# A change to a kernel

A Trainium2 kernel in Tile. Each change is traced through the code before it is run; then its result is given, and at the end why.

## The inputs

From the reference program:

~~~python
D_MODEL = 1024
BATCH = 1
SEQ = 1024
DEPTH = 1
NSA_HEADS = 8
NSA_KV_GROUPS = 2
NSA_HEAD_DIM = 64
NSA_HPG = NSA_HEADS // NSA_KV_GROUPS
CMP_BLOCK = 32
CMP_STRIDE = 16
CMP_HIDDEN = 2 * NSA_HEAD_DIM
SEL_BLOCK = 64
SEL_TOP_N = 8
SEL_QBLK = 64
WINDOW = 512
WIN_QBLK = 128
ROPE_THETA = 500000.0
ROPE_DIM = NSA_HEAD_DIM // 4
GDN_HEADS = 4
GDN_HEAD_DIM = 128
GDN_CONV = 4
GDN_CHUNK = 64
NSA_WIDTH = NSA_HEADS * NSA_HEAD_DIM
NSA_KV_WIDTH = NSA_KV_GROUPS * NSA_HEAD_DIM
GDN_WIDTH = GDN_HEADS * GDN_HEAD_DIM
MIX_WIDTH = NSA_WIDTH + GDN_WIDTH
D_FF = ((8 * D_MODEL + 3 * 256 - 1) // (3 * 256)) * 256
OFF_NSA_KV = NSA_WIDTH
OFF_NSA_GATE = OFF_NSA_KV + 6 * NSA_KV_WIDTH
OFF_GDN_QKV = OFF_NSA_GATE + 3 * NSA_HEADS
OFF_GDN_Z = OFF_GDN_QKV + 3 * GDN_WIDTH
OFF_GDN_B = OFF_GDN_Z + GDN_WIDTH
OFF_GDN_A = OFF_GDN_B + GDN_HEADS
IN_WIDTH = OFF_GDN_A + GDN_HEADS
SPLIT_POINTS = (OFF_NSA_KV, OFF_NSA_GATE, OFF_GDN_QKV, OFF_GDN_Z, OFF_GDN_B, OFF_GDN_A)
def setup_inputs(seed: int = 0) -> dict:
    key = jax.random.key(seed)
    ks = jax.random.split(key, 20)
    f32 = jnp.float32
    L = DEPTH
    def nrm(k, shape, scale):
        return jax.random.normal(k, shape, f32) * scale
    x = nrm(ks[0], (BATCH, SEQ, D_MODEL), 1.0)
    positions = jnp.tile(jnp.arange(SEQ, dtype=jnp.int32)[None, :], (BATCH, 1))
    norm1_g = 1.0 + nrm(ks[1], (L, D_MODEL), 0.02)
    w_in = nrm(ks[2], (L, D_MODEL, IN_WIDTH), D_MODEL ** -0.5)
    cmp_pos = nrm(ks[3], (L, 2, CMP_BLOCK, NSA_HEAD_DIM), 0.1)
    cmp_w1 = nrm(ks[4], (L, 2, CMP_BLOCK * NSA_HEAD_DIM, CMP_HIDDEN), (CMP_BLOCK * NSA_HEAD_DIM) ** -0.5)
    cmp_w2 = nrm(ks[5], (L, 2, CMP_HIDDEN, NSA_HEAD_DIM), CMP_HIDDEN ** -0.5)
    nsa_norm_g = 1.0 + nrm(ks[6], (L, NSA_WIDTH), 0.02)
    gdn_conv_w = nrm(ks[7], (L, GDN_CONV, 3 * GDN_WIDTH), GDN_CONV ** -0.5)
    gdn_a_log = jnp.log(jax.random.uniform(ks[8], (L, GDN_HEADS), f32, 1.0, 16.0))
    dt = jnp.exp(jax.random.uniform(ks[9], (L, GDN_HEADS), f32, math.log(1e-3), math.log(1e-1)))
    gdn_dt_bias = dt + jnp.log(-jnp.expm1(-dt))
    gdn_norm_g = 1.0 + nrm(ks[10], (L, GDN_HEAD_DIM), 0.02)
    w_out = nrm(ks[11], (L, MIX_WIDTH, D_MODEL), MIX_WIDTH ** -0.5)
    norm2_g = 1.0 + nrm(ks[12], (L, D_MODEL), 0.02)
    w_gate = nrm(ks[13], (L, D_MODEL, D_FF), D_MODEL ** -0.5)
    w_up = nrm(ks[14], (L, D_MODEL, D_FF), D_MODEL ** -0.5)
    w_down = nrm(ks[15], (L, D_FF, D_MODEL), D_FF ** -0.5)
    final_g = 1.0 + nrm(ks[16], (D_MODEL,), 0.02)
    return {"x": x, "positions": positions, "norm1_g": norm1_g, "w_in": w_in, "cmp_pos": cmp_pos,
            "cmp_w1": cmp_w1, "cmp_w2": cmp_w2, "nsa_norm_g": nsa_norm_g, "gdn_conv_w": gdn_conv_w,
            "gdn_a_log": gdn_a_log, "gdn_dt_bias": gdn_dt_bias, "gdn_norm_g": gdn_norm_g, "w_out": w_out,
            "norm2_g": norm2_g, "w_gate": w_gate, "w_up": w_up, "w_down": w_down, "final_g": final_g}
def setup_inputs(seed=0):
    import zlib
    import numpy as np
    out = dict(_drawn_inputs(seed))
    spreads = {}
    factors = {'nsa_norm_g': 4.494, 'gdn_norm_g': 7.026, 'norm2_g': 4.784, 'final_g': 2.857}
    for name, (base, spread) in spreads.items():
        noise = np.random.default_rng([zlib.crc32(name.encode()), seed]).standard_normal(out[name].shape)
        drawn = base * np.exp(spread * noise) if base else spread * noise
        out[name] = __import__('jax').numpy.asarray(drawn.astype(out[name].dtype))
    for name, factor in factors.items():
        out[name] = (out[name] * factor).astype(out[name].dtype)
    return out
~~~

## The kernel

This version passes the check below. Parts that the changes do not touch are left out, as marked.

~~~python
import math
from contextlib import ExitStack
import numpy as np
import concourse.bass as bass
import concourse.tile as tile
from concourse import mybir
from concourse._compat import with_exitstack
F32 = mybir.dt.float32
F32R = mybir.dt.float32r
I32 = mybir.dt.int32
AF = mybir.ActivationFunctionType
ALU = mybir.AluOpType
AX = mybir.AxisListType
PSUM = bass.MemoryType.PSUM
DRAM = bass.MemoryType.DRAM
P = 128
T = 1024
D = 1024
NT = T // P
KD = D // P
F = 2816
NF = F // P
NCMP = 63
EPS = 1e-6
NEG = -1e30
BIG = 1e9
TOKW = (288, 256, 256, 256, 256, 256, 256)
TOKO = tuple(int(v) for v in np.cumsum((0,) + TOKW))
INVF = (1.0, 0.1939227432012558, 0.03760603070259094, 0.007292664609849453,
        0.0014142135623842478, 0.00027424818836152554, 5.3182957344688475e-05,
        1.0313385246263351e-05)
CST = {}
def _constants():
    cols = []
    def add(name, a):
        a = np.ascontiguousarray(np.broadcast_to(a, (P, a.shape[-1])), dtype=np.float32)
        CST[name] = (sum(c.shape[1] for c in cols), a.shape[1])
        cols.append(a)
# ... lines 39 to 49 left out
    ms, as_ = [], []
# ... lines 51 to 61 left out
CONST = _constants()
VEC = {"g1": (0, 8), "g2": (8, 8), "gf": (16, 8), "nsag": (24, 4), "conv": (28, 48),
       "gdng": (76, 1), "alog": (77, 4), "dtb": (81, 4)}
NVEC = 85
@with_exitstack
def hybrid_block(ctx, tc, xT, xN, pos, cst_d, vec_d, w_tok, w_gdn, cw1, cw2, cpos, w_out, w_gu, w_dn, out):
    nc = tc.nc
    uid = [0]
    def nm(s):
        uid[0] += 1
        return f"{s}_{uid[0]}"
    def mk(pool, shape, tag, dtype=F32, bufs=1):
        return pool.tile(list(shape), dtype, name=nm(tag), tag=tag, bufs=bufs)
    def pool(name, side=None, space=None):
        st = ExitStack()
        kw = {} if space is None else {"space": space}
        p_ = st.enter_context(tc.tile_pool(name=name, bufs=1, side=side, reuse_waits="tile", **kw))
        return p_, st
    def f32(ap):
        return ap.bitcast(F32)
    def bc(ap, shape):
        return ap.to_broadcast(list(shape))
    def flat(ap):
        return ap.rearrange("p h t -> p (h t)")
    def h4(ap):
        return ap.rearrange("p (h t) -> p h t", h=4)
    mm = nc.tensor.matmul
    tpose = nc.tensor.transpose
    act = nc.scalar.activation
    dma = nc.sync.dma_start
    V = nc.vector
    G = nc.gpsimd
    def split3(ps, lhs, rhs, first, last):
        (lh, ll), (rh, rl) = lhs, rhs
        mm(ps, lhsT=lh, rhs=rh, start=first, stop=False)
        mm(ps, lhsT=lh, rhs=rl, start=False, stop=False)
        mm(ps, lhsT=ll, rhs=rh, start=False, stop=last)
    dr = ctx.enter_context(tc.tile_pool(name="dr", bufs=1, space=DRAM))
    def dram(shape, tag):
        return mk(dr, shape, tag)
    HS = 16512
# ... lines 103 to 113 left out
    def chunk_view(d, c):
        return d[c * 4:(c + 1) * 4, 0:P * P].rearrange("h (s t) -> s h t", t=P)
    def diag_view(d):
        return bass.AP(tensor=d.tensor, offset=d.offset, ap=[[HS // 4, P], [P, 32], [1, 32]])
    pc = ctx.enter_context(tc.tile_pool(name="pc", bufs=1))
# ... lines 119 to 121 left out
    def C(name):
        o, w = CST[name]
        return cst[:, o:o + w]
    def VC(name):
        o, w = VEC[name]
        return vec[:, o:o + w]
    ident = C("ident")
    lowr = mk(pc, [P, P], "lowr", F32R)
    ones = mk(pc, [P, P], "ones")
# ... lines 131 to 143 left out
    pw, pw_x = pool("pw")
    def wprep(src, K, w, lo=None, tag="w", bufs=2, pl=None, rawbufs=3):
        pl = pl or pw
        wt = mk(pl, [P, 2, K, w], tag, F32R, bufs)
        step = max(1, 512 // w)
        for k0 in range(0, K, step):
            n = min(step, K - k0)
            raw = mk(pl, [P, n, w], "wraw", F32, rawbufs)
            dma(raw, src[:, k0:k0 + n, :])
            act(out=wt[:, 0, k0:k0 + n, :], in_=raw, func=AF.Copy)
            (lo or G).tensor_tensor(out=wt[:, 1, k0:k0 + n, :], in0=raw,
                                    in1=f32(wt[:, 0, k0:k0 + n, :]), op=ALU.subtract)
        return wt
    def tok_src(c):
        return w_tok[:, KD * TOKO[c]:KD * TOKO[c + 1]].rearrange("p (k w) -> p k w", k=KD)
    def proj_tok(c, evac, bank, wt=None):
        w = TOKW[c]
        wt = wt if wt is not None else wprep(tok_src(c), KD, w)
        for i in range(NT):
            ps = bank("mm")
            ts_ = slice(i * P, (i + 1) * P)
            for k in range(KD):
                split3(ps[:, :w], (xh[:, k, ts_], xl[:, k, ts_]), (wt[:, 0, k, :], wt[:, 1, k, :]),
                       k == 0, k == KD - 1)
            evac(i, ps[:, :w])
    p1, p1_x = pool("p1")
    psa, psa_x = pool("psa", space=PSUM)
    def banka(tag):
        return mk(psa, [P, 512], tag, F32, {"mm": 6, "b": 2}[tag])
# ... lines 173 to 179 left out
        V.tensor_tensor(out=w0[:, 1, k, :], in0=raw, in1=f32(w0[:, 0, k, :]), op=ALU.subtract)
        for hf in range(2):
# ... lines 182 to 186 left out
    def evac_z(c):
        def f(i, ps):
            zt = mk(p1, [P, 256], "zt", F32, 3)
            act(out=zt, in_=ps[:, :256], func=AF.Copy)
            dma(zD[i, :, c * 256:(c + 1) * 256], zt)
            if c == 0:
                V.tensor_copy(sm[:, i, :], ps[:, 256:288])
        return f
# ... lines 195 to 202 left out
    G.tensor_tensor(out=rstd1, in0=ssx, in1=C("mhalf")[:, :NT], op=ALU.pow)
    for hf in range(2):
        ps = banka("b")
# ... lines 206 to 209 left out
    V.tensor_tensor(out=sm, in0=sm, in1=bc(rstd1.unsqueeze(2), [P, NT, 32]), op=ALU.mult)
# ... lines 211 to 216 left out
    V.tensor_tensor(out=ang, in0=bc(posf.unsqueeze(2), [P, NT, 8]), in1=bc(C("invf").unsqueeze(1), [P, NT, 8]),
                    op=ALU.mult)
    MAGIC = 1.5 * 2.0 ** 23
# ... lines 220 to 222 left out
    V.tensor_scalar(nn, nn, MAGIC, None, op0=ALU.subtract)
    V.tensor_scalar(nh, nn, 1.0 / 2048.0, MAGIC, op0=ALU.mult, op1=ALU.add)
    V.tensor_scalar(nh, nh, MAGIC, 2048.0, op0=ALU.subtract, op1=ALU.mult)
    V.tensor_tensor(out=nn, in0=nn, in1=nh, op=ALU.subtract)
    def cut(v, bits):
        m, e = math.frexp(v)
        return math.ldexp(math.floor(m * 2 ** bits), e - bits)
    rest = 2.0 * math.pi
    for step in range(4):
# ... lines 232 to 239 left out
    V.scalar_tensor_tensor(out=nn, in0=nn, scalar=-2.0, in1=nn, op0=ALU.mult, op1=ALU.mult)
    for o in (0, 8):
        V.tensor_scalar(cs16[:, :, o:o + 8], nn, 1.0, None, op0=ALU.add)
    def rope(q3, i, H):
        t1 = mk(pw, [P, H, 16], "rp1", F32, 2)
        t2 = mk(pw, [P, H, 16], "rp2", F32, 2)
        G.tensor_tensor(out=t1, in0=q3[:, :, 0:16], in1=bc(cs16[:, i, :].unsqueeze(1), [P, H, 16]), op=ALU.mult)
        G.tensor_tensor(out=t2[:, :, 0:8], in0=q3[:, :, 8:16], in1=bc(sn16[:, i, 0:8].unsqueeze(1), [P, H, 8]),
                        op=ALU.mult)
        G.tensor_tensor(out=t2[:, :, 8:16], in0=q3[:, :, 0:8], in1=bc(sn16[:, i, 8:16].unsqueeze(1), [P, H, 8]),
                        op=ALU.mult)
        G.tensor_tensor(out=q3[:, :, 0:16], in0=t1, in1=t2, op=ALU.add)
# ... lines 252 to 254 left out
    def evac_cmp(i, ps):
        ck = cks[i] = mk(p1, [P, 256], "ck", F32, 8)
        act(out=ck, in_=ps, func=AF.Copy, scale=rstd1[:, i:i + 1])
        rope(ck[:, 0:128].rearrange("p (h d) -> p h d", d=64), i, 2)
# ... lines 259 to 295 left out
        V.scalar_tensor_tensor(out=y, in0=th, scalar=1.0, in1=y, op0=ALU.add, op1=ALU.mult)
# ... lines 297 to 325 left out
    def bank(tag):
        return mk(pps, [P, 512], tag, F32, {"mm": 2, "a": 3, "b": 2, "c": 1}[tag])
    pg, pg_x = pool("pg")
    def gdn_proj(ft):
        wt = wprep(w_gdn[:, ft], KD, P, tag="w")
        prev = None
        for hf in range(2):
# ... lines 333 to 357 left out
    def sv(o):
        return sm[:, :, o:o + 4]
    def small(tag, pl=None):
        return mk(pl or pgs, [P, NT, 4], tag)
    act(out=gate, in_=sm[:, :, 0:24], func=AF.Tanh, scale=0.5)
    V.tensor_scalar(gate, gate, 0.5, 0.5, op0=ALU.mult, op1=ALU.add)
    beta = small("beta")
    act(out=beta, in_=sv(24), func=AF.Tanh, scale=0.5)
    V.tensor_scalar(beta, beta, 0.5, 0.5, op0=ALU.mult, op1=ALU.add)
    gx = small("gx")
    V.tensor_tensor(out=gx, in0=sv(28), in1=bc(VC("dtb").unsqueeze(1), [P, NT, 4]), op=ALU.add)
    ge = small("ge")
    V.tensor_scalar(ge, gx, -1.0, None, op0=ALU.mult)
    V.tensor_tensor(out=ge, in0=ge, in1=gx, op=ALU.min)
    act(out=ge, in_=ge, func=AF.Exp)
    gs = small("gs")
    V.tensor_scalar(gs, ge, 2.0, None, op0=ALU.add)
    V.reciprocal(gs, gs)
    V.tensor_tensor(out=gs, in0=gs, in1=ge, op=ALU.mult)
    V.tensor_tensor(out=ge, in0=gs, in1=gs, op=ALU.mult)
# ... lines 378 to 380 left out
        V.tensor_tensor(out=gp, in0=gp, in1=ge, op=ALU.mult)
        V.tensor_scalar(gp, gp, 2.0 / kk, None, op0=ALU.add)
    V.tensor_tensor(out=gp, in0=gp, in1=gs, op=ALU.mult)
    V.scalar_tensor_tensor(out=gp, in0=gx, scalar=0.0, in1=gp, op0=ALU.max, op1=ALU.add)
# ... lines 385 to 387 left out
    V.scalar_tensor_tensor(out=gg, in0=gp, scalar=-1.0, in1=bc(ea.unsqueeze(1), [P, NT, 4]),
                           op0=ALU.mult, op1=ALU.mult)
# ... lines 390 to 392 left out
    V.tensor_tensor(out=glo, in0=gg, in1=f32(ghi), op=ALU.subtract)
    ps = bank("c")
    g2 = gg.rearrange("p c h -> p (c h)")
# ... lines 396 to 408 left out
    fk = small("fk")
    def load_qk(pl, c):
        qk = mk(pl, [P, 2, 4, P], "qk", F32, 2)
        dma(qk, gD[0:8, :, c * P:(c + 1) * P].rearrange("(a h) p t -> p a h t", a=2))
        return qk
    for c in range(NT):
# ... lines 415 to 423 left out
        G.tensor_tensor(out=rk[:, c, :], in0=ssk[:, c, :], in1=C("mhalf")[:, 0:4], op=ALU.pow)
        V.tensor_tensor(out=fb[:, c, :], in0=rk[:, c, :], in1=beta[:, c, :], op=ALU.mult)
        cs_ = mk(pg, [P, 4], "cs", F32, 2)
        V.tensor_tensor(out=cs_, in0=rk[:, c, :], in1=fb[:, c, :], op=ALU.mult)
# ... lines 428 to 433 left out
        E = mk(pg, [P, 4, P], "E", F32, 2)
# ... lines 435 to 449 left out
        G.affine_select(ga, ga, pattern=[[0, 4], [1, P]], compare_op=ALU.is_gt, fill=0.0, base=0,
                        channel_multiplier=-1)
        dma(chunk_view(gaD, c), ga)
        G.affine_select(gq, gq, pattern=[[0, 4], [1, P]], compare_op=ALU.is_ge, fill=0.0, base=0,
                        channel_multiplier=-1)
        dma(gqD[c], gq)
    V.tensor_scalar(ssq, ssq, 4.0 * EPS, None, op0=ALU.add)
    V.scalar_tensor_tensor(out=fv, in0=ssk, scalar=0.5, in1=rk, op0=ALU.mult, op1=ALU.mult)
    V.tensor_tensor(out=fk, in0=edl, in1=rk, op=ALU.mult)
# ... lines 459 to 469 left out
        V.tensor_tensor(out=tv, in0=bc(xi[:, 0:r + 1, r:r + 1], [P, r + 1, n]),
                        in1=bc(bd[:, r:r + 1, r + 1:32], [P, r + 1, n]), op=ALU.mult)
        V.tensor_tensor(out=xi[:, 0:r + 1, r + 1:32], in0=xi[:, 0:r + 1, r + 1:32], in1=tv, op=ALU.subtract)
    dma(diag_view(uD), xi)
    xt = mk(pg, [P, 32, 32], "bd")
# ... lines 475 to 482 left out
    S = mk(ph, [P, 4, P], "S", F32, 2)
    G.memset(S, 0.0)
    def four(ps, lhs, rhs):
        for h in range(4):
            mm(ps[:, h * P:(h + 1) * P], lhsT=lhs(h), rhs=rhs(h), start=True, stop=True)
    def pt4(tag, bufs=1):
        return mk(ph, [P, 4, P], tag, F32, bufs)
    def inv_chunk(c):
# ... lines 491 to 504 left out
        t1 = pt4("t1")
        V.tensor_tensor(out=flat(t1), in0=flat(t0), in1=p_, op=ALU.subtract)
        p_ = bank("a")
        four(p_, lambda h: n1[:, h, :], lambda h: u0[:, h, :])
        u1 = pt4("u1")
        V.tensor_tensor(out=flat(u1), in0=flat(u0), in1=p_, op=ALU.subtract)
        p_ = bank("a")
        four(p_, lambda h: b2[:, h, :], lambda h: t1[:, h, :])
        n2 = pt4("n1", 2)
        act(out=flat(n2), in_=p_, func=AF.Copy)
        p_ = bank("a")
        four(p_, lambda h: n2[:, h, :], lambda h: u1[:, h, :])
        u2 = pt4("u2", 2)
        V.tensor_tensor(out=flat(u2), in0=flat(u1), in1=p_, op=ALU.subtract)
        return u2
    def scan_chunk(c, u2, S):
        cs = slice(c * P, (c + 1) * P)
        qk = load_qk(ph, c)
        vT = pt4("vT")
        dma(vT, gD[8:12, :, cs].rearrange("h p t -> p h t"))
        pt = bank("b")
        for h in range(4):
            tpose(pt[:, h * P:(h + 1) * P], vT[:, h, :], ident)
        vt = pt4("vt")
        for h in range(4):
            act(out=vt[:, h, :], in_=pt[:, h * P:(h + 1) * P], func=AF.Copy, scale=fv[:, c, h:h + 1])
        ks = pt4("ks")
        if c < NT - 1:
            pt = bank("b")
            for h in range(4):
                tpose(pt[:, h * P:(h + 1) * P], qk[:, 1, h, :], ident)
            for h in range(4):
                act(out=ks[:, h, :], in_=pt[:, h * P:(h + 1) * P], func=AF.Copy, scale=fk[:, c, h:h + 1])
        p_ = bank("a")
        four(p_, lambda h: qk[:, 1, h, :], lambda h: S[:, h, :])
        X = pt4("X")
# ... lines 541 to 546 left out
        for h in range(4):
            act(out=vn[:, h, :], in_=p_[:, h * P:(h + 1) * P], func=AF.Copy, scale=fb[:, c, h:h + 1])
        Sn = None
        if c < NT - 1:
# ... lines 551 to 559 left out
        for h in range(4):
            act(out=o[:, h, :], in_=p_[:, h * P:(h + 1) * P], func=AF.Copy, scale=egc[:, c, h:h + 1])
        gq = pt4("gq")
        dma(gq, gqD[c])
        p_ = bank("a")
        four(p_, lambda h: gq[:, h, :], lambda h: vn[:, h, :])
        V.tensor_tensor(out=flat(o), in0=flat(o), in1=p_, op=ALU.add)
        sq = pt4("sq")
        act(out=flat(sq), in_=flat(o), func=AF.Square)
        so = mk(ph, [P, 2, 4], "so", F32, 2)
        V.tensor_reduce(out=so[:, 0, :], in_=sq, axis=AX.X, op=ALU.add)
        V.tensor_scalar(so[:, 0, :], so[:, 0, :], 4.0 / P, None, op0=ALU.mult)
        V.scalar_tensor_tensor(out=so[:, 0, :], in0=ssq[:, c, :], scalar=4.0 * EPS * P, in1=so[:, 0, :],
                               op0=ALU.mult, op1=ALU.add)
        G.tensor_tensor(out=so[:, 1, :], in0=so[:, 0, :], in1=C("mhalf")[:, 0:4], op=ALU.pow)
        V.tensor_scalar(so[:, 1, :], so[:, 1, :], rstd1[:, c:c + 1], None, op0=ALU.mult)
        zt = mk(ph, [P, 512], "zt", F32, 1)
# ... lines 577 to 579 left out
        th = mk(ph, [P, 512], "zth", F32, 1)
        act(out=th, in_=zt, func=AF.Tanh, scale=hr)
        V.scalar_tensor_tensor(out=zt, in0=th, scalar=1.0, in1=zt, op0=ALU.add, op1=ALU.mult)
        on = pt4("on")
# ... lines 584 to 587 left out
        for h in range(4):
            tpose(pt[:, h * P:(h + 1) * P], on[:, h, :], ident)
        mg = mk(ph, [P, 2, 512], "mg", F32R, 1)
        act(out=mg[:, 0], in_=pt, func=AF.Copy, scale=VC("gdng"))
        V.scalar_tensor_tensor(out=mg[:, 1], in0=pt, scalar=VC("gdng"), in1=f32(mg[:, 0]),
                               op0=ALU.mult, op1=ALU.subtract)
        for a in range(2):
            dma(mgD[:, a, :, cs], f32(mg[:, a]).rearrange("p (h t) -> p h t", h=4))
        return Sn
    u2 = inv_chunk(0)
    for c in range(NT):
        nxt = inv_chunk(c + 1) if c < NT - 1 else None
        S = scan_chunk(c, u2, S)
        u2 = nxt
    def evac_k(i, ps):
        kt = mk(pw, [P, 256], "kst", F32, 2)
        act(out=kt, in_=ps, func=AF.Copy, scale=rstd1[:, i:i + 1])
        rope(kt.rearrange("p (h d) -> p h d", d=64), i, 4)
        dma(kD[i], kt)
    def evac_v(i, ps):
        vt = mk(pw, [P, 4, P], "vst", F32R, 2)
        p4 = ps.rearrange("p (h d) -> p h d", d=64)
        act(out=vt[:, :, 0:64], in_=p4, func=AF.Copy, scale=rstd1[:, i:i + 1])
        V.scalar_tensor_tensor(out=vt[:, :, 64:128], in0=p4, scalar=rstd1[:, i:i + 1], in1=f32(vt[:, :, 0:64]),
                               op0=ALU.mult, op1=ALU.subtract)
        dma(vD[i], f32(vt).rearrange("p h d -> p (h d)"))
    def evac_q(g):
        def f(i, ps):
            qt = mk(pw, [P, 256], "kst", F32, 2)
            act(out=qt, in_=ps, func=AF.Copy, scale=rstd1[:, i:i + 1])
            rope(qt.rearrange("p (h d) -> p h d", d=64), i, 4)
            dma(qD[g, i], qt)
        return f
    ph_x.close()
    pgs_x.close()
    pk, pk_x = pool("pk", side="right")
    KSs = [mk(pk, [P, 2, T], f"kss{a}", F32R) for a in range(2)]
    KSw = [mk(pk, [P, 2, NT, 192], f"ksw{a}", F32R) for a in range(2)]
    for a, kc in ((0, kch), (1, kcl)):
        for g in range(2):
            G.tensor_scalar(KSw[a][:, g, :, P:192], bc(f32(kc)[:, g, :].unsqueeze(1), [P, NT, 64]), 1.0, 1.0,
                            op0=ALU.mult, op1=ALU.mult)
    def keys(i):
        ts_ = slice(i * P, (i + 1) * P)
        kt = mk(pk, [P, 256], "kt", F32, 2)
        dma(kt, kD[i])
        k2 = mk(pk, [P, 2, 4, 2, 64], "k2", F32, 1)
        src = bc(kt.rearrange("p (s d) -> p s d", d=64).unsqueeze(2), [P, 4, 2, 64])
        act(out=k2[:, 0].bitcast(F32R), in_=src, func=AF.Copy)
        V.tensor_tensor(out=k2[:, 1], in0=src, in1=k2[:, 0], op=ALU.subtract)
        for a in range(2):
            pt = bank("b")
            for s in range(4):
                tpose(pt[:, s * P:(s + 1) * P], k2[:, a, s].rearrange("p a d -> p (a d)"), ident)
            pv = pt.rearrange("p (b g t) -> p b g t", b=2, g=2)
            act(out=KSs[a][:, :, ts_], in_=pv[:, 0], func=AF.Copy)
            V.tensor_copy(KSw[a][:, :, i, 0:P], pv[:, 1])
    def prep_q(i, g):
# ... lines 646 to 649 left out
        act(out=qh[:, :, 0, :].bitcast(F32R), in_=q3, func=AF.Copy)
        (V if i < 1 else G).tensor_tensor(out=qh[:, :, 1, :], in0=q3, in1=qh[:, :, 0, :], op=ALU.subtract)
        pt = bank("b")
        for h in range(4):
            tpose(pt[:, h * P:(h + 1) * P], qh[:, h].rearrange("p a d -> p (a d)"), ident)
        QS = mk(pk, [P, 4, P], "QS", F32R, 2)
        act(out=flat(QS), in_=pt, func=AF.Copy)
        return QS
    us = [dict(i=i, g=g) for i in range(NT) for g in range(2)]
# ... lines 659 to 665 left out
    proj_tok(4, evac_v, bank)
    pw_x.close()
    px_x.close()
    pmx, pmx_x = pool("pmx")
    mn = mk(pmx, [P, 4, T], "mn")
    nms = mk(pmx, [P, 2, NT], "nms")
    pn, pn_x = pool("pn")
    psx.close()
    pps3, ps3x = pool("pps3", space=PSUM)
    def bank(tag):
        return mk(pps3, [P, 512], tag, F32, {"mm": 1, "a": 3, "b": 3, "c": 1}[tag])
    VS = mk(pn, [P, NT, 4, P], "vs", F32R)
    for i in range(NT):
        dma(f32(VS[:, i]).rearrange("p h d -> p (h d)"), vD[i])
    def slc_pieces(i):
        n = P * (i + 1)
        k = -(-n // 512)
        return [(j * n // k, (j + 1) * n // k) for j in range(k)]
    caus = C("caus")
    far = C("far")
    def scores(u):
        i, g, QS = u["i"], u["g"], u["QS"]
        rs = mk(pn, [P, 3, 4], "rs", F32, 2)
        gr = mk(pn, [P, 3, 4], "gr", F32, 2)
        mx = mk(pn, [P, 4, 8], "mx", F32, 2)
        gts = gate[:, i, g * 12:(g + 1) * 12].rearrange("p (h b) -> p b h", b=3)
        PC = mk(pn, [P, 4, 68], "PC", F32, 2)
# ... lines 693 to 699 left out
        for h in range(4):
            hp, hh = divmod(h, 2)
            if hh == 0:
                Pw[hp] = mk(pn, [P, 2, 640], "Pw", F32, 4)
            pr = Pw[hp][:, hh]
            first = 3e38
            if hh == 0:
                s2 = bank("a")
            o = hh * 192
            for a in range(2):
                mm(s2[:, o:o + 192], lhsT=QS[:, h, :], rhs=KSw[a][:, g, i, :], start=(a == 0), stop=(a == 1))
            V.tensor_tensor_reduce(out=PC[:, h, 1:65], in0=s2[:, o + P:o + 192], in1=C("cmpm")[:, i * 64:(i + 1) * 64],
                                   scale=-0.125, scalar=3e38, op0=ALU.add, op1=ALU.min, accum_out=mx[:, h, 2:3])
            act(out=PC[:, h, 1:65], in_=PC[:, h, 1:65], func=AF.Exp, scale=-1.0, bias=mx[:, h, 2:3],
                accum_out=rs[:, 0, h:h + 1])
            if np_:
# ... lines 716 to 719 left out
                V.tensor_tensor_reduce(out=pr[:, 0:np_ * P], in0=s1[:, 0:np_ * P],
                                       in1=far if np_ == 4 else far[:, P:P + np_ * P], scale=-0.125, scalar=3e38,
                                       op0=ALU.add, op1=ALU.min, accum_out=mx[:, h, 0:1])
                first = mx[:, h, 0:1]
            V.tensor_tensor_reduce(out=pr[:, np_ * P:nw], in0=s2[:, o:o + P], in1=caus, scale=-0.125, scalar=first,
                                   op0=ALU.add, op1=ALU.min, accum_out=mx[:, h, 1:2])
            act(out=pr[:, 0:nw], in_=pr[:, 0:nw], func=AF.Exp, scale=-1.0, bias=mx[:, h, 1:2],
                accum_out=rs[:, 2, h:h + 1])
            yield 0.5 + 0.13 * (np_ + 1)
        V.reciprocal(gr[:, 0, :], rs[:, 0, :])
        V.reciprocal(gr[:, 2, :], rs[:, 2, :])
        V.tensor_tensor(out=gr[:, 2, :], in0=gr[:, 2, :], in1=gts[:, 2, :], op=ALU.mult)
# ... lines 732 to 734 left out
        if i >= 4:
            V.tensor_tensor(out=PC[:, :, 1:65], in0=PC[:, :, 1:65], in1=bc(gr[:, 0, :].unsqueeze(2), [P, 4, 64]),
                            op=ALU.mult)
            sc = mk(pn, [P, 3, 16], "sc", F32, 2)
            win = bass.AP(tensor=PC.tensor, offset=PC.offset, ap=[list(PC.ap[0]), [4, 16], [1, 5], [68, 4]])
            V.tensor_reduce(out=sc[:, 0, :], in_=win, axis=AX.XY, op=ALU.add)
# ... lines 741 to 744 left out
            V.match_replace(out=sc[:, 2, :], in_to_replace=sc[:, 1, 0:8], in_values=sc[:, 0, :], imm_value=5e9)
            bm = mk(pn, [P, 16], "bm", F32, 2)
            V.tensor_scalar(bm, sc[:, 2, :], 2e9, NEG, op0=ALU.is_lt, op1=ALU.mult)
            gc_ = gts[:, 0, :]
        else:
            V.tensor_tensor(out=gr[:, 0, :], in0=gr[:, 0, :], in1=gts[:, 0, :], op=ALU.mult)
            gc_ = gr[:, 0, :]
        for h in range(4):
            pr = Pw[h // 2][:, h % 2, 0:nw]
            G.tensor_scalar(pr, pr, gr[:, 2, h:h + 1], 1.0, op0=ALU.mult, op1=ALU.mult)
        G.tensor_tensor(out=PC[:, :, 1:65], in0=PC[:, :, 1:65], in1=bc(gc_.unsqueeze(2), [P, 4, 64]), op=ALU.mult)
        yield 3.0 if i >= 4 else 0.6
        for h in range(4):
            hp, hh = divmod(h, 2)
            if hh == 0:
                Ps[hp] = mk(pn, [P, 2, T], "Ps", F32, 3)
            pr = Ps[hp][:, hh]
            first = 3e38
            for (a0, a1) in slc_pieces(i):
# ... lines 764 to 767 left out
                if e > a0:
                    if bm is None:
                        msk = far[:, P:P + e - a0]
                        o_, i_ = pr[:, a0:e], s1[:, 0:e - a0]
                    else:
                        msk = bc(bm[:, a0 // 64:e // 64].unsqueeze(2), [P, (e - a0) // 64, 64])
                        o_ = pr[:, a0:e].rearrange("p (b k) -> p b k", k=64)
                        i_ = s1[:, 0:e - a0].rearrange("p (b k) -> p b k", k=64)
                    V.tensor_tensor_reduce(out=o_, in0=i_, in1=msk, scale=-0.125, scalar=first, op0=ALU.add,
                                           op1=ALU.min, accum_out=mx[:, h, 3 + a0 // 256:4 + a0 // 256])
                    first = mx[:, h, 3 + a0 // 256:4 + a0 // 256]
                if a1 == ns:
                    V.tensor_tensor_reduce(out=pr[:, i * P:ns], in0=s1[:, i * P - a0:ns - a0], in1=caus,
                                           scale=-0.125, scalar=first, op0=ALU.add, op1=ALU.min,
                                           accum_out=mx[:, h, 7:8])
            act(out=pr[:, 0:ns], in_=pr[:, 0:ns], func=AF.Exp, scale=-1.0, bias=mx[:, h, 7:8],
                accum_out=rs[:, 1, h:h + 1])
            if hh == 1:
                h2 = slice(hp * 2, hp * 2 + 2)
                V.reciprocal(gr[:, 1, h2], rs[:, 1, h2])
                V.tensor_tensor(out=gr[:, 1, h2], in0=gr[:, 1, h2], in1=gts[:, 1, h2], op=ALU.mult)
                for h_ in (h - 1, h):
                    G.tensor_scalar(Ps[hp][:, h_ % 2, 0:ns], Ps[hp][:, h_ % 2, 0:ns], gr[:, 1, h_:h_ + 1], 1.0,
                                    op0=ALU.mult, op1=ALU.mult)
            yield 0.3 + 0.13 * (i + 1)
    LAG = 3
    def values(u):
        i, g, PC, np_ = (u[k] for k in ("i", "g", "PC", "np_"))
        todo = []
        for hp in range(2):
            Pw, Ps = u["Pw"][hp], u["Ps"][hp]
            blk = [(Pw, b, VS[:, i - np_ + b, 2 + g, :]) for b in range(np_ + 1)]
            blk += [(Ps, b, VS[:, b, g, :]) for b in range(i + 1)]
            pairs = [None] + [blk[b:b + 2] for b in range(0, len(blk), 2)]
            po = []
            def products(hp, n_, K, vs, PT, po, last):
                if n_ == 0:
                    po.append(bank("c"))
                po = po[0]
                for b_, v in enumerate(vs):
                    for a in range(2):
                        mm(po[:, 0:256], lhsT=v, rhs=PT[0:K, a, b_ * 256:(b_ + 1) * 256],
                           start=(n_ == 0 and a == 0), stop=(last and b_ == len(vs) - 1 and a == 1))
                if last:
                    tmp = mk(pn, [64, 256], "otmp", F32, 2)
                    act(out=tmp, in_=po[64:128, 0:256], func=AF.Copy)
                    V.tensor_tensor(out=mn[hp * 64:(hp + 1) * 64, g * 2:g * 2 + 2, i * P:(i + 1) * P],
                                    in0=po[0:64, 0:256].rearrange("p (h t) -> p h t", h=2),
                                    in1=tmp.rearrange("p (h t) -> p h t", h=2), op=ALU.add)
            for n_, pp in enumerate(pairs):
                pt = bank("b")
                if pp is None:
                    K, w, vs = 64, 256, [vcs[:, g, :]]
                    for hh in range(2):
                        tpose(pt[0:64, hh * P:(hh + 1) * P], PC[:, hp * 2 + hh, 1:65], ident)
                else:
                    K, w, vs = P, len(pp) * 256, [v for _, _, v in pp]
                    for b_, (src, b, _) in enumerate(pp):
                        for hh in range(2):
                            o_ = b_ * 256 + hh * P
                            tpose(pt[:, o_:o_ + P], src[:, hh, b * P:(b + 1) * P], ident)
                PT = mk(pn, [P, 2, 512], "PT", F32R, LAG + 1)
                act(out=PT[0:K, 0, 0:w], in_=pt[0:K, 0:w], func=AF.Copy)
                V.tensor_tensor(out=PT[0:K, 1, 0:w], in0=pt[0:K, 0:w], in1=f32(PT[0:K, 0, 0:w]), op=ALU.subtract)
                todo.append((products, (hp, n_, K, vs, PT, po, n_ == len(pairs) - 1)))
                if len(todo) > LAG:
                    fn, a_ = todo.pop(0)
                    fn(*a_)
                yield w / 512 * 0.6
        for fn, a_ in todo:
            fn(*a_)
            yield 0.3
    def nsa_square(i):
        sq = mk(pmx, [P, 4, P], "wx", F32, 2)
        act(out=sq, in_=mn[:, :, i * P:(i + 1) * P], func=AF.Square)
        G.tensor_tensor(out=sq[:, 0:2], in0=sq[:, 0:2], in1=sq[:, 2:4], op=ALU.add)
        G.tensor_tensor(out=sq[:, 0], in0=sq[:, 0], in1=sq[:, 1], op=ALU.add)
        pt = bank("b")
        mm(pt[:, 0:2], lhsT=sq[:, 0], rhs=ones[:, 0:2], start=True, stop=True)
        V.tensor_scalar(nms[:, 0, i:i + 1], pt[:, 0:1], 1.0 / 512.0, EPS, op0=ALU.mult, op1=ALU.add)
    def nsa_rstd(hf, pl, bank):
        G.tensor_tensor(out=nms[:, 1, hf * 4:hf * 4 + 4], in0=nms[:, 0, hf * 4:hf * 4 + 4],
                        in1=C("mhalf")[:, 0:4], op=ALU.pow)
        pt = bank("b" if hf == 0 else "n")
        for j in range(4):
            mm(pt[:, j * P:(j + 1) * P], lhsT=bc(nms[:, 1, hf * 4 + j:hf * 4 + j + 1], [P, P]), rhs=ident,
               start=True, stop=True)
        rBn = mk(pl, [P, 512], "rBn")
        act(out=rBn, in_=pt, func=AF.Copy)
        return rBn
    mgt = {}
    def wob(hf, dt):
        hs = slice(hf * 512, (hf + 1) * 512)
        if dt == 0:
            mgt[hf] = mk(pn, [P, 2, 4, 512], "mgt", F32R, 1)
            dma(f32(mgt[hf]), mgD[:, :, :, hs])
        wt = wprep(w_out[:, 1, dt], 4, P, tag="wo", bufs=2, pl=pmx, rawbufs=2)
        xt = mk(pmx, [P, 512], "xt", F32, 2)
        dma(xt, xT[:, dt, hs])
        ps = bank("mm")
        for k in range(4):
            split3(ps, (wt[:, 0, k, :], wt[:, 1, k, :]), (mgt[hf][:, 0, k, :], mgt[hf][:, 1, k, :]), k == 0, k == 3)
            yield 1.0
        wx = mk(pn, [P, 512], "wx", F32, 1)
        act(out=wx, in_=ps, func=AF.Copy)
        G.tensor_tensor(out=xt, in0=xt, in1=wx, op=ALU.add)
        dma(x2D[:, dt, hs], xt)
        yield 0.1
    def merge(*gens):
        gens = [[gn, sum(w), 0.0] for gn, w in gens if gn is not None]
        while gens:
            st = min(gens, key=lambda v: v[2] / v[1])
            try:
                st[2] += next(st[0])
            except StopIteration:
                gens.remove(st)
    fill = [(hf, dt) for hf in range(2) for dt in range(KD)]
    order = [(i, g) for i in range(NT) for g in range(2)]
    def wa(i):
        n = min(i, 4) + 1
        return [0.5 + 0.13 * n] * 4 + [3.0 if i >= 4 else 0.6] + [0.3 + 0.13 * (i + 1)] * 4
    def wc(i):
        n = min(i, 4) + i + 2
        return [0.3 + 0.35 + n * 0.3] * 2
    def mns_split(hf, pl):
        ms_ = mk(pl, [P, 2, 4, 512], "mns", F32R, 1)
        for k in range(4):
            gk = VC("nsag")[:, k:k + 1]
            mk_ = mn[:, k, hf * 512:(hf + 1) * 512]
            act(out=ms_[:, 0, k], in_=mk_, func=AF.Copy, scale=gk)
            V.scalar_tensor_tensor(out=ms_[:, 1, k], in0=mk_, scalar=gk, in1=f32(ms_[:, 0, k]),
                                   op0=ALU.mult, op1=ALU.subtract)
        return ms_
    def woa(hf, dt, ms_, rBn, pl, bank):
        hs = slice(hf * 512, (hf + 1) * 512)
        wt = wprep(w_out[:, 0, dt], 4, P, tag="wo", bufs=2, pl=pl, rawbufs=2)
        xt = mk(pl, [P, 512], "xt", F32, 2)
        dma(xt, x2D[:, dt, hs])
        ps = bank("mm")
        for k in range(4):
            split3(ps, (wt[:, 0, k, :], wt[:, 1, k, :]), (ms_[:, 0, k], ms_[:, 1, k]), k == 0, k == 3)
            yield 1.0
        wx = flat(mk(pl, [P, 4, P], "wx", F32, 2))
        V.tensor_tensor(out=wx, in0=ps, in1=rBn, op=ALU.mult)
        (V if hf else G).tensor_tensor(out=x2[:, dt, hs], in0=wx, in1=xt, op=ALU.add)
        yield 0.1
    merge((scores(us[0]), wa(0)))
    for n_, (i, g) in enumerate(order):
        last = n_ + 1 == len(order)
        if n_ + 2 < len(order):
            us[n_ + 2]["QS"] = prep_q(*order[n_ + 2])
        if last:
            pk_x.close()
            p4a, p4a_x = pool("p4a", side="right")
            x2 = mk(p4a, [P, KD, T], "x2")
            pms, pms_x = pool("pms", side="right")
            ms_ = mns_split(0, pms)
            rBn = nsa_rstd(0, pms, bank)
            filler = (v for dt in range(KD) for v in woa(0, dt, ms_, rBn, pmx, bank))
        else:
            filler = (v for _ in range(1 + (n_ == 14)) for v in wob(*fill.pop(0)))
        merge((None if last else scores(us[n_ + 1]), None if last else wa(order[n_ + 1][0])),
              (values(us[n_]), wc(i)), (filler, [4.1 * KD if last else 4.1 * (1 + (n_ == 14))]))
        if g == 1:
            nsa_square(i)
    pms_x.close()
    pn_x.close()
    ps3x.close()
    pps2, ps2x = pool("pps2", space=PSUM)
    def bank2(tag="mm"):
        return mk(pps2, [P, 512], tag, F32, {"mm": 6, "n": 2}[tag])
    p4, p4_x = pool("p4", side="right")
    hh_ = mk(p4, [P, KD, T], "hh", F32R)
    hl_ = mk(p4, [P, KD, T], "hl", F32R)
    rB = mk(p4, [P, T], "rB")
    p5, p5_x = pool("p5")
    def sumsq(sqa, dt, o, w, eng):
        s_ = sqa if dt == 0 else mk(p4, [P, 512], "s_", F32, 2)
        act(out=s_[:, :w], in_=x2[:, dt, o:o + w], func=AF.Square)
        if dt:
            eng.tensor_tensor(out=sqa[:, :w], in0=sqa[:, :w], in1=s_[:, :w], op=ALU.add)
    def rnorm(sqa, w):
        n = w // P
        ps = bank2("n")
        for j in range(n):
            mm(ps[:, 2 * j:2 * j + 2], lhsT=sqa[:, j * P:(j + 1) * P], rhs=ones[:, 0:2], start=True, stop=True)
        ms = mk(p4, [P, 2, 4], "ms4", F32, 2)
        V.tensor_scalar(ms[:, 0, 0:n], ps[:, 0:2 * n:2], 1.0 / D, EPS, op0=ALU.mult, op1=ALU.add)
        G.tensor_tensor(out=ms[:, 1, 0:n], in0=ms[:, 0, 0:n], in1=C("mhalf")[:, 0:n], op=ALU.pow)
        ps = bank2("n")
        for j in range(n):
            mm(ps[:, j * P:(j + 1) * P], lhsT=bc(ms[:, 1, j:j + 1], [P, P]), rhs=ident, start=True, stop=True)
        return ps
    def split_x2(hf, dt, sqa):
        hs = slice(hf * 512, (hf + 1) * 512)
        g2 = VC("g2")[:, dt:dt + 1]
        act(out=hh_[:, dt, hs], in_=x2[:, dt, hs], func=AF.Copy, scale=g2)
        V.scalar_tensor_tensor(out=hl_[:, dt, hs], in0=x2[:, dt, hs], scalar=g2, in1=f32(hh_[:, dt, hs]),
                               op0=ALU.mult, op1=ALU.subtract)
        sumsq(sqa, dt, hf * 512, 512, V)
    ms_ = mns_split(1, p5)
    rBn = nsa_rstd(1, p5, bank2)
    sqa = [mk(p4, [P, 512], "sqa", F32, 2) for _ in range(2)]
    for dt in range(KD):
        for _ in woa(1, dt, ms_, rBn, pmx, bank2):
            pass
        split_x2(0, dt, sqa[0])
        if dt:
            split_x2(1, dt - 1, sqa[1])
    split_x2(1, KD - 1, sqa[1])
    for hf in range(2):
        act(out=rB[:, hf * 512:(hf + 1) * 512], in_=rnorm(sqa[hf], 512), func=AF.Copy)
    p5_x.close()
    pmx_x.close()
    pm, pm_x = pool("pm")
    GF = 2
    for f0 in range(0, NF, GF):
        fs = list(range(f0, min(NF, f0 + GF)))
        acts = {}
        wds = {}
        for f in fs:
            wg = wprep(w_gu[:, f, 0], KD, P, tag="wgu", bufs=3, pl=pm)
            wu = wprep(w_gu[:, f, 1], KD, P, tag="wgu", bufs=3, pl=pm)
            for hf in range(2):
                hs = slice(hf * 512, (hf + 1) * 512)
                pair = []
                for wt in (wg, wu):
                    ps = bank2()
                    for k in range(KD):
                        split3(ps, (wt[:, 0, k, :], wt[:, 1, k, :]), (hh_[:, k, hs], hl_[:, k, hs]),
                               k == 0, k == KD - 1)
                    t_ = mk(pm, [P, 512], "gu", F32, 4)
                    V.tensor_tensor(out=t_, in0=ps, in1=rB[:, hs], op=ALU.mult)
                    pair.append(t_)
                act(out=pair[0], in_=pair[0], func=AF.Silu)
                G.tensor_tensor(out=pair[0], in0=pair[0], in1=pair[1], op=ALU.mult)
                a_ = mk(pm, [P, 2, 512], "act", F32R, 5)
                act(out=a_[:, 0], in_=pair[0], func=AF.Copy)
                V.tensor_tensor(out=a_[:, 1], in0=pair[0], in1=f32(a_[:, 0]), op=ALU.subtract)
                acts[f, hf] = a_
            wds[f] = wprep(w_dn[:, f].rearrange("p (k w) -> p k w", w=P), KD, P, tag="wd", bufs=3, pl=pm)
        lastg = fs[-1] == NF - 1
        step = 256 if lastg else 512
        for o in range(0, T, step):
            hf, q = divmod(o, 512)
            if lastg:
                sqa = mk(p4, [P, 512], "sqa", F32, 2)
            for dt in range(KD):
                ps = bank2()[:, 0:step]
                for f in fs:
                    a_ = acts[f, hf][:, :, q:q + step]
                    split3(ps, (wds[f][:, 0, dt, :], wds[f][:, 1, dt, :]), (a_[:, 0], a_[:, 1]),
                           f == fs[0], f == fs[-1])
                V.tensor_tensor(out=x2[:, dt, o:o + step], in0=x2[:, dt, o:o + step], in1=ps, op=ALU.add)
                if lastg:
                    sumsq(sqa, dt, o, step, G if o + step < T else V)
            if lastg:
                ps = rnorm(sqa, step)
                for dt in range(KD):
                    V.scalar_tensor_tensor(out=x2[:, dt, o:o + step], in0=x2[:, dt, o:o + step],
                                           scalar=VC("gf")[:, dt:dt + 1], in1=ps[:, 0:step],
                                           op0=ALU.mult, op1=ALU.mult)
                    if dt % 4 == 3:
                        dma(out[:, dt - 3:dt + 1, o:o + step], x2[:, dt - 3:dt + 1, o:o + step])
    pm_x.close()
    p4_x.close()
    p4a_x.close()
    ps2x.close()
_INS = ["xT", "xN", "pos", "cst", "vec", "w_tok", "w_gdn", "cw1", "cw2", "cpos", "w_out", "w_gu", "w_dn"]
def _layout(x, positions, norm1_g, w_in, cmp_pos, cmp_w1, cmp_w2, nsa_norm_g, gdn_conv_w, gdn_a_log,
            gdn_dt_bias, gdn_norm_g, w_out, norm2_g, w_gate, w_up, w_down, final_g):
    x = np.asarray(x)[0]
    a = {}
    a["xT"] = x.T.reshape(KD, P, T).transpose(1, 0, 2)
    a["xN"] = x
    a["pos"] = np.asarray(positions)[0].reshape(NT, P).T
    a["cst"] = CONST
    def col(v):
        return np.asarray(v).reshape(-1, P).T
    def rep(v):
        return np.broadcast_to(np.asarray(v).reshape(1, -1), (P, np.asarray(v).size))
    def heads(v):
        v = np.asarray(v)
        return v.reshape((2, 2, 2, 64) + v.shape[1:]).swapaxes(1, 2).reshape(v.shape)
    conv = np.asarray(gdn_conv_w)[0].reshape(4, 12, P).transpose(2, 1, 0).reshape(P, 48)
    a["vec"] = np.concatenate([col(norm1_g[0]), col(norm2_g[0]), col(final_g), col(heads(nsa_norm_g[0])), conv,
                               col(gdn_norm_g[0]), rep(gdn_a_log[0]), rep(gdn_dt_bias[0])], axis=1)
    w = np.asarray(w_in)[0]
    def slot(s):
        return w[:, 512 + 128 * s:512 + 128 * (s + 1)]
    z = w[:, 2840:3352]
    small = np.concatenate([w[:, 1280:1304], w[:, 3352:3360]], axis=1)
    chunks = [np.concatenate([z[:, :256], small], axis=1), z[:, 256:],
              np.concatenate([slot(0), slot(1)], axis=1),
              np.concatenate([slot(2), slot(4)], axis=1),
              np.concatenate([slot(3), slot(5)], axis=1),
              w[:, 0:256], w[:, 256:512]]
    a["w_tok"] = np.concatenate([c.reshape(KD, P, -1).transpose(1, 0, 2).reshape(P, -1) for c in chunks], axis=1)
    a["w_gdn"] = w[:, 1304:2840].reshape(KD, P, 12, P).transpose(1, 2, 0, 3)
    a["cw1"] = np.asarray(cmp_w1)[0].reshape(2, 16, P, P).transpose(2, 0, 1, 3)
    a["cw2"] = np.concatenate([np.asarray(cmp_w2)[0][v] for v in (0, 0, 1)], axis=1)
    a["cpos"] = np.asarray(cmp_pos)[0].reshape(2, 16, P).transpose(2, 0, 1)
    wo = np.asarray(w_out)[0]
    a["w_out"] = np.concatenate([heads(wo[:512]), wo[512:]], axis=0).reshape(2, 4, P, KD, P).transpose(2, 0, 3, 1, 4)
    a["w_gu"] = np.stack([np.asarray(v)[0].reshape(KD, P, NF, P).transpose(1, 2, 0, 3) for v in (w_gate, w_up)], axis=2)
    a["w_dn"] = np.asarray(w_down)[0].reshape(NF, P, D).transpose(1, 0, 2)
    return {k: np.ascontiguousarray(v) for k, v in a.items()}
def kernel(**inputs):
    import concourse.bacc as _bacc
    from concourse.bass_utils import run_bass_kernel_spmd as _run
    arrays = _layout(**inputs)
    nc = _bacc.Bacc("TRN2", target_bir_lowering=False, num_devices=1)
    feeds, args = {}, []
    for name in _INS:
        feeds[f"in_{name}"] = arrays[name]
        args.append(nc.dram_tensor(f"in_{name}", arrays[name].shape, mybir.dt.from_np(arrays[name].dtype),
                                   kind="ExternalInput").ap())
    args.append(nc.dram_tensor("out_0", (P, KD, T), F32, kind="ExternalOutput").ap())
# ... lines 1086 to 1091 left out
~~~

## The check

Each version is built for the chip and then run in the instruction-level simulator with its race detector on. The run must end, and the outputs must be finite and agree with the reference within bounds. A version can fail by a data race, a semaphore race, a deadlock, NaN or inf, wrong values, a read of memory that it has not written, or a refusal by the build. The simulator fills memory that was never written with NaN and refuses most reads of bytes that still belong to an earlier tile. Tile gives a tile its slot at its first write; tiles of one tag take their slots in the order in which the code first writes them, while other ready work may be reordered; a deadlock over slots is found when the kernel is built.

## Change 1, to the kernel above

~~~diff
--- before.py
+++ after.py
@@ -909,8 +909,35 @@
             yield 1.0
         wx = flat(mk(pl, [P, 4, P], "wx", F32, 2))
         V.tensor_tensor(out=wx, in0=ps, in1=rBn, op=ALU.mult)
-        (V if hf else G).tensor_tensor(out=x2[:, dt, hs], in0=wx, in1=xt, op=ALU.add)
+        V.tensor_tensor(out=x2[hf][:, dt], in0=wx, in1=xt, op=ALU.add)
         yield 0.1
+    def sumsq(sqa, hf, dt, o, w, eng):
+        s_ = sqa if dt == 0 else mk(p4a, [P, 512], "s_", F32, 2)
+        act(out=s_[:, :w], in_=x2[hf][:, dt, o:o + w], func=AF.Square)
+        if dt:
+            eng.tensor_tensor(out=sqa[:, :w], in0=sqa[:, :w], in1=s_[:, :w], op=ALU.add)
+    def split_x2(hf, dt, sqa, eng):
+        g2 = VC("g2")[:, dt:dt + 1]
+        act(out=hh_[hf][:, dt], in_=x2[hf][:, dt], func=AF.Copy, scale=g2)
+        V.scalar_tensor_tensor(out=hl_[hf][:, dt], in0=x2[hf][:, dt], scalar=g2, in1=f32(hh_[hf][:, dt]),
+                               op0=ALU.mult, op1=ALU.subtract)
+        sumsq(sqa, hf, dt, 0, 512, eng)
+    def half_tiles(hf, pl):
+        for d, t, ty in ((x2, "x2", F32), (hh_, "hh", F32R), (hl_, "hl", F32R)):
+            d[hf] = mk(pl, [P, KD, 512], f"{t}{hf}", ty)
+    x2, hh_, hl_, sqa = {}, {}, {}, {}
+    def rnorm(sqa, w, bank, tag):
+        n = w // P
+        ps = bank(tag)
+        for j in range(n):
+            mm(ps[:, 2 * j:2 * j + 2], lhsT=sqa[:, j * P:(j + 1) * P], rhs=ones[:, 0:2], start=True, stop=True)
+        ms = mk(p4a, [P, 2, 4], "ms4", F32, 2)
+        V.tensor_scalar(ms[:, 0, 0:n], ps[:, 0:2 * n:2], 1.0 / D, EPS, op0=ALU.mult, op1=ALU.add)
+        G.tensor_tensor(out=ms[:, 1, 0:n], in0=ms[:, 0, 0:n], in1=C("mhalf")[:, 0:n], op=ALU.pow)
+        ps = bank(tag)
+        for j in range(n):
+            mm(ps[:, j * P:(j + 1) * P], lhsT=bc(ms[:, 1, j:j + 1], [P, P]), rhs=ident, start=True, stop=True)
+        return ps
     merge((scores(us[0]), wa(0)))
     for n_, (i, g) in enumerate(order):
         last = n_ + 1 == len(order)
@@ -919,11 +946,17 @@
         if last:
             pk_x.close()
             p4a, p4a_x = pool("p4a", side="right")
-            x2 = mk(p4a, [P, KD, T], "x2")
+            half_tiles(0, p4a)
+            rB = mk(p4a, [P, T], "rB")
+            sqa[0] = mk(p4a, [P, 512], "sqa", F32, 2)
             pms, pms_x = pool("pms", side="right")
             ms_ = mns_split(0, pms)
             rBn = nsa_rstd(0, pms, bank)
-            filler = (v for dt in range(KD) for v in woa(0, dt, ms_, rBn, pmx, bank))
+            def woa_first():
+                for dt in range(KD):
+                    yield from woa(0, dt, ms_, rBn, pmx, bank)
+                    split_x2(0, dt, sqa[0], G)
+            filler = woa_first()
         else:
             filler = (v for _ in range(1 + (n_ == 14)) for v in wob(*fill.pop(0)))
         merge((None if last else scores(us[n_ + 1]), None if last else wa(order[n_ + 1][0])),
@@ -937,49 +970,30 @@
     def bank2(tag="mm"):
         return mk(pps2, [P, 512], tag, F32, {"mm": 6, "n": 2}[tag])
     p4, p4_x = pool("p4", side="right")
-    hh_ = mk(p4, [P, KD, T], "hh", F32R)
-    hl_ = mk(p4, [P, KD, T], "hl", F32R)
-    rB = mk(p4, [P, T], "rB")
+    half_tiles(1, p4)
     p5, p5_x = pool("p5")
-    def sumsq(sqa, dt, o, w, eng):
-        s_ = sqa if dt == 0 else mk(p4, [P, 512], "s_", F32, 2)
-        act(out=s_[:, :w], in_=x2[:, dt, o:o + w], func=AF.Square)
-        if dt:
-            eng.tensor_tensor(out=sqa[:, :w], in0=sqa[:, :w], in1=s_[:, :w], op=ALU.add)
-    def rnorm(sqa, w):
-        n = w // P
-        ps = bank2("n")
-        for j in range(n):
-            mm(ps[:, 2 * j:2 * j + 2], lhsT=sqa[:, j * P:(j + 1) * P], rhs=ones[:, 0:2], start=True, stop=True)
-        ms = mk(p4, [P, 2, 4], "ms4", F32, 2)
-        V.tensor_scalar(ms[:, 0, 0:n], ps[:, 0:2 * n:2], 1.0 / D, EPS, op0=ALU.mult, op1=ALU.add)
-        G.tensor_tensor(out=ms[:, 1, 0:n], in0=ms[:, 0, 0:n], in1=C("mhalf")[:, 0:n], op=ALU.pow)
-        ps = bank2("n")
-        for j in range(n):
-            mm(ps[:, j * P:(j + 1) * P], lhsT=bc(ms[:, 1, j:j + 1], [P, P]), rhs=ident, start=True, stop=True)
-        return ps
-    def split_x2(hf, dt, sqa):
-        hs = slice(hf * 512, (hf + 1) * 512)
-        g2 = VC("g2")[:, dt:dt + 1]
-        act(out=hh_[:, dt, hs], in_=x2[:, dt, hs], func=AF.Copy, scale=g2)
-        V.scalar_tensor_tensor(out=hl_[:, dt, hs], in0=x2[:, dt, hs], scalar=g2, in1=f32(hh_[:, dt, hs]),
-                               op0=ALU.mult, op1=ALU.subtract)
-        sumsq(sqa, dt, hf * 512, 512, V)
     ms_ = mns_split(1, p5)
     rBn = nsa_rstd(1, p5, bank2)
-    sqa = [mk(p4, [P, 512], "sqa", F32, 2) for _ in range(2)]
+    act(out=rB[:, 0:512], in_=rnorm(sqa[0], 512, bank2, "n"), func=AF.Copy)
+    sqa[1] = mk(p4a, [P, 512], "sqa", F32, 2)
     for dt in range(KD):
         for _ in woa(1, dt, ms_, rBn, pmx, bank2):
             pass
-        split_x2(0, dt, sqa[0])
-        if dt:
-            split_x2(1, dt - 1, sqa[1])
-    split_x2(1, KD - 1, sqa[1])
-    for hf in range(2):
-        act(out=rB[:, hf * 512:(hf + 1) * 512], in_=rnorm(sqa[hf], 512), func=AF.Copy)
+        split_x2(1, dt, sqa[1], G)
+    act(out=rB[:, 512:T], in_=rnorm(sqa[1], 512, bank2, "n"), func=AF.Copy)
     p5_x.close()
     pmx_x.close()
     pm, pm_x = pool("pm")
+    prev = None
+    def final(hf, o, w, r_, dt):
+        xs = x2[hf][:, dt, o:o + w]
+        if dt % 4 < 2 or hf == 0:
+            V.scalar_tensor_tensor(out=xs, in0=xs, scalar=VC("gf")[:, dt:dt + 1], in1=r_, op0=ALU.mult, op1=ALU.mult)
+        else:
+            act(out=xs, in_=xs, func=AF.Copy, scale=VC("gf")[:, dt:dt + 1])
+            G.tensor_tensor(out=xs, in0=xs, in1=r_, op=ALU.mult)
+        if dt % 4 == 3:
+            dma(out[:, dt - 3:dt + 1, hf * 512 + o:hf * 512 + o + w], x2[hf][:, dt - 3:dt + 1, o:o + w])
     GF = 2
     for f0 in range(0, NF, GF):
         fs = list(range(f0, min(NF, f0 + GF)))
@@ -994,7 +1008,7 @@
                 for wt in (wg, wu):
                     ps = bank2()
                     for k in range(KD):
-                        split3(ps, (wt[:, 0, k, :], wt[:, 1, k, :]), (hh_[:, k, hs], hl_[:, k, hs]),
+                        split3(ps, (wt[:, 0, k, :], wt[:, 1, k, :]), (hh_[hf][:, k], hl_[hf][:, k]),
                                k == 0, k == KD - 1)
                     t_ = mk(pm, [P, 512], "gu", F32, 4)
                     V.tensor_tensor(out=t_, in0=ps, in1=rB[:, hs], op=ALU.mult)
@@ -1007,28 +1021,28 @@
                 acts[f, hf] = a_
             wds[f] = wprep(w_dn[:, f].rearrange("p (k w) -> p k w", w=P), KD, P, tag="wd", bufs=3, pl=pm)
         lastg = fs[-1] == NF - 1
-        step = 256 if lastg else 512
-        for o in range(0, T, step):
-            hf, q = divmod(o, 512)
+        for hf, o, w in ((0, 0, 512), (1, 0, 256), (1, 256, 256)) if lastg else ((0, 0, 512), (1, 0, 512)):
+            end = lastg and o == 256
             if lastg:
-                sqa = mk(p4, [P, 512], "sqa", F32, 2)
+                sq = mk(p4a, [P, 512], "sqa", F32, 2)
             for dt in range(KD):
-                ps = bank2()[:, 0:step]
+                ps = bank2()[:, 0:w]
                 for f in fs:
-                    a_ = acts[f, hf][:, :, q:q + step]
+                    a_ = acts[f, hf][:, :, o:o + w]
                     split3(ps, (wds[f][:, 0, dt, :], wds[f][:, 1, dt, :]), (a_[:, 0], a_[:, 1]),
                            f == fs[0], f == fs[-1])
-                V.tensor_tensor(out=x2[:, dt, o:o + step], in0=x2[:, dt, o:o + step], in1=ps, op=ALU.add)
+                xs = x2[hf][:, dt, o:o + w]
+                V.tensor_tensor(out=xs, in0=xs, in1=ps, op=ALU.add)
                 if lastg:
-                    sumsq(sqa, dt, o, step, G if o + step < T else V)
+                    sumsq(sq, hf, dt, o, w, V if end else G)
+                    if prev is not None:
+                        final(*prev, dt)
             if lastg:
-                ps = rnorm(sqa, step)
-                for dt in range(KD):
-                    V.scalar_tensor_tensor(out=x2[:, dt, o:o + step], in0=x2[:, dt, o:o + step],
-                                           scalar=VC("gf")[:, dt:dt + 1], in1=ps[:, 0:step],
-                                           op0=ALU.mult, op1=ALU.mult)
-                    if dt % 4 == 3:
-                        dma(out[:, dt - 3:dt + 1, o:o + step], x2[:, dt - 3:dt + 1, o:o + step])
+                r_ = rB[:, o:o + w] if hf == 0 else rB[:, 512 + o:512 + o + w]
+                act(out=r_, in_=rnorm(sq, w, bank2, "n"), func=AF.Copy)
+                prev = (hf, o, w, r_)
+    for dt in range(KD):
+        final(*prev, dt)
     pm_x.close()
     p4_x.close()
     p4a_x.close()
~~~

### Trace

1. Inventory of the diff.
- `woa`: the final add is always on V, into `x2[hf][:, dt]`.
- New `sumsq`, `split_x2`, `half_tiles` and `rnorm` stand before the merge loop. Their scratch tags `s_` and `ms4` are in `p4a`.
- Last unit: `half_tiles(0, p4a)` makes `x20`, `hh0`, `hl0`. `rB` and `sqa` also go to `p4a`. The filler becomes `woa_first`, which adds `split_x2` on G.
- After the merge: `half_tiles(1, p4)`, an early `rnorm(sqa[0], ...)`, and half 1 split inside its own loop.
- New `final` and `prev`. Gate and up matmuls index `hh_[hf][:, k]`.
- Down projection: pieces (0,0,512), (1,0,256), (1,256,256) in the last group. The norm factor is copied to `rB` by `act(out=r_, in_=rnorm(sq, w, bank2, "n"))`, and `final` runs one piece late.

2. `woa` for hf=0. `xt` has shape [P,512], `wx` is a flattened [P,512], and `x2[0][:, dt]` is [P,512]. The operands are SBUF on V, so they are legal. The dict `x2` is filled by `half_tiles(0, p4a)` before the generator is first advanced. The names in the closures are bound by then: `x2, hh_, hl_, sqa = {}, {}, {}, {}` stands before the loop, and `p4a` is assigned in the last unit. This closes.

3. `woa_first` trips. At dt=0, `s_ = sqa`, so Square writes `sqa[0]` and no add follows. At dt=1 `s_` is a fresh slot and G adds it. At dt=7 the eighth square goes in. All 512 columns are written. G touches only SBUF here. `hh_[0][:, dt]` is written by ACT as F32R and read by V through `f32`. This closes.

4. Is there SBUF space during the last unit? The left side holds `pmx` and `pn`, which close only later; the right side holds `p4a` and `pms`. Bytes per partition:
- `pn`: VS 16384, Pw 4×5120=20480, Ps 3×8192=24576, PT 4×4096=16384, otmp 2×1024=2048, mgt 16384, wx 2048, PC 2×1088=2176, rs 96, gr 96, mx 256, sc 384, bm 128. The sum is 101440.
- `pmx`: mn 16384, nms 64, wo 2×4096=8192, wraw 2×2048=4096, xt 4096, wx 4096. The sum is 36928.
- `p4a`: x20, hh0, hl0 at 8×512×4=16384 each give 49152; rB 4096, sqa 4096, s_ 4096, ms4 2×32=64. The sum is 61504.
- `pms`: mns 16384, rBn 2048. The sum is 18432.

The total is 101440+36928+61504+18432 = 218304 bytes, without `pc`. The Trainium skill's SBUF page gives about 208 KiB usable per partition on trn2, 212992 bytes, after the DMA scratch. The total is 5312 above that.

5. Does the same count fit the passing code, as a test of the method? There `p4a` held only `x2`, 32768 bytes, so the sum is 101440+36928+32768+18432 = 189568. That leaves 23424 bytes for `pc`, which is consistent. `pc` holds at least ones 512, lowr 512 and `cst`, whose `cmpm` alone is 512 columns or 2048 bytes. The excess therefore grows to over 8 KiB. Can a pool shrink? `pn_x.close()` comes after the merge, and `values(us[15])` still uses PT, VS and Ps while the filler writes `hh0`. `p4a` is opened at the top of that unit and closed at the end of the kernel. Both regions are live together, so the space is refused.

6. `half_tiles(1, p4)` after the merge: another 49152 on the right, but `pn` and `pms` are gone. 61504+49152+36928, plus `p5` of 18432, gives 166016 plus `pc`. This fits.

7. `rnorm(sqa[0], 512, bank2, "n")`: n=4. The first bank gets columns 0 to 7, read as `0:8:2`, which gives four values. The second bank gets four 128-column blocks covering 512. `act(out=rB[:, 0:512], ...)` matches [P,512]. For half 1, `rB[:, 512:T]` matches too.

8. Slots of `sqa` (bufs 2): `sqa[0]`, `sqa[1]`, then three `sq` tiles. The third tile takes the slot of `sqa[0]`, last read in the early `rnorm`. The fifth takes the first `sq`'s slot, whose last reader is the matmuls of its own `rnorm`. No cycle follows.

9. Down projection, last group (NF=22, so fs=[20,21]). Piece (0,0,512): `ps` is [P,512], and `acts[f,0][:, :, 0:512]` matches. `r_ = rB[:, 0:512]` overwrites the norm2 factor; its last readers, the hf=0 gate and up multiplies of f=21, come earlier in the code and are tracked. The copy is [P,512] to [P,512].

10. Piece (1,0,256): `r_ = rB[:, 512:768]`, width 256. In `rnorm` with w=256, n=2, so the loop writes only `ps[:, 0:128]` and `ps[:, 128:256]`, then runs `return ps`. `bank2` makes [P,512]. Is it cut anywhere? The removed code read `in1=ps[:, 0:step]`; the new line `act(out=r_, in_=rnorm(sq, w, bank2, "n"), func=AF.Copy)` has no cut. The output has 256 elements per partition and the input 512. This is an operand shape mismatch when the instruction is traced. Were it let through, columns 256 to 511 would be bytes that this tile never wrote. Piece (1,256,256) repeats it.

11. `final`: at hf=1, dt%4 in {2,3}, ACT scales and G multiplies with `r_` in SBUF, which is legal for G. The DMA at dt=3 and 7 covers four dt rows and columns `hf*512+o` onward, so the three pieces cover 0 to 1023 once. `final` for piece 0 runs within piece 1 and touches only `x2[0]`. `prev` is assigned before the loop. No fault here.

12. Order and races: Tile tracks all new accesses, and no manual semaphore is touched. Two faults remain, both independent of schedule. The activation with 256 output columns and 512 input columns is met while the instructions are traced. The space excess of the last unit is met when pools are placed. Both point to a refusal at build time, before any simulation. A lenient builder on the shape would turn that one into a read of unwritten PSUM, but the space count would still stand. The forecast is a build refusal.

Verdict before the run: the build refuses it (chance of passing: 4 in 100).

### Result

The version was refused by the build.

~~~text
AssertionError: activation free size mismatch: AP[0] has 256 elements per partition, AP[1] has 512 elements per partition
  line 1101, in kernel: hybrid_block(tc, *args)
  line 1042, in hybrid_block: act(out=r_, in_=rnorm(sq, w, bank2, "n"), func=AF.Copy)
~~~

## Why change 1 failed

Another version passed the same check. Against the failing version (the hunks that bear on the fault; 6 others are left out):

~~~diff
--- before.py
+++ after.py
@@ -889,8 +889,8 @@
     def wc(i):
         n = min(i, 4) + i + 2
         return [0.3 + 0.35 + n * 0.3] * 2
-    def mns_split(hf, pl):
-        ms_ = mk(pl, [P, 2, 4, 512], "mns", F32R, 1)
+    def mns_split(hf, pl, tag):
+        ms_ = mk(pl, [P, 2, 4, 512], tag, F32R, 1)
         for k in range(4):
             gk = VC("nsag")[:, k:k + 1]
             mk_ = mn[:, k, hf * 512:(hf + 1) * 512]
@@ -911,8 +911,8 @@
         V.tensor_tensor(out=wx, in0=ps, in1=rBn, op=ALU.mult)
         V.tensor_tensor(out=x2[hf][:, dt], in0=wx, in1=xt, op=ALU.add)
         yield 0.1
-    def sumsq(sqa, hf, dt, o, w, eng):
-        s_ = sqa if dt == 0 else mk(p4a, [P, 512], "s_", F32, 2)
+    def sumsq(sqa, hf, dt, o, w, eng, pl):
+        s_ = sqa if dt == 0 else flat(mk(pl, [P, 4, P], "wx", F32, 2))
         act(out=s_[:, :w], in_=x2[hf][:, dt, o:o + w], func=AF.Square)
         if dt:
             eng.tensor_tensor(out=sqa[:, :w], in0=sqa[:, :w], in1=s_[:, :w], op=ALU.add)
@@ -937,7 +937,7 @@
         ps = bank(tag)
         for j in range(n):
             mm(ps[:, j * P:(j + 1) * P], lhsT=bc(ms[:, 1, j:j + 1], [P, P]), rhs=ident, start=True, stop=True)
-        return ps
+        return ps[:, 0:w]
     merge((scores(us[0]), wa(0)))
     for n_, (i, g) in enumerate(order):
         last = n_ + 1 == len(order)
@@ -947,11 +947,10 @@
             pk_x.close()
             p4a, p4a_x = pool("p4a", side="right")
             half_tiles(0, p4a)
-            rB = mk(p4a, [P, T], "rB")
-            sqa[0] = mk(p4a, [P, 512], "sqa", F32, 2)
-            pms, pms_x = pool("pms", side="right")
-            ms_ = mns_split(0, pms)
-            rBn = nsa_rstd(0, pms, bank)
+            rB = [mk(p4a, [P, 512], "rB0")]
+            sqa[0] = mk(p4a, [P, 512], "sqa", F32, 1)
+            ms_ = mns_split(0, pn, "mgt")
+            rBn = nsa_rstd(0, p4a, bank)
             def woa_first():
                 for dt in range(KD):
                     yield from woa(0, dt, ms_, rBn, pmx, bank)
~~~

In the last group the pieces are `(0, 0, 512), (1, 0, 256), (1, 256, 256)`. `rnorm(sq, w, bank2, "n")` takes a whole `[P, 512]` bank. With w=256, n is 2, so only `ps[:, 0:128]` and `ps[:, 128:256]` are written, yet `return ps` hands back all 512 columns. For the first piece both sides have 512, so it passes. For the second, `r_ = rB[:, 512 + o:512 + o + w]` has 256 elements per partition, and `act(out=r_, in_=rnorm(sq, w, bank2, "n"), func=AF.Copy)` is traced with 256 against 512, the two numbers in the message.

The rule, equal free sizes for an activation's operands, comes from the message. In the passing kernel `rnorm` also returned the whole bank, but the reader in the last group cut it with `in1=ps[:, 0:step]`; the other call copied a full 512. The change moved the read into an `act` and lost the cut.

`return ps[:, 0:w]` cures it: exactly the written columns are read. The build refuses this version, so no program exists and nothing reaches a chip.

The trace in hindsight. The forecast was right. Step 10 decided it: output 256, input 512, first met at piece (1,0,256). No step's arithmetic proved false. The sums recount: 101440 + 36928 + 61504 + 18432 = 218304, which is 5312 above 212992. That space refusal (steps 4, 5 and 12) is not shown by the result, since the assertion came first while tracing; whether the build would have refused it is not run. The 5312 leaves `pc` out; only step 5's figure of over 8 KiB adds some of the parts of `pc` that can be read. The passing version lacks this excess: it puts `mns` in the `mgt` slot, drops `s_`, and has 55360 bytes in `p4a`, so 101440 + 36928 + 55360 = 193728 without `pc`.

To carry over. When a helper returns a whole PSUM bank and a change moves its reader to another instruction, check that the slice the old reader applied is still there for every piece width, the narrow ones in particular.
